# A change to a kernel

A Trainium2 kernel in raw Bass. Each change is traced through the code before it is run; then its result is given, and at the end why.

## The inputs

From the reference program:

~~~python
D_MODEL = 1024
BATCH = 1
SEQ = 512
DEPTH = 1
CHUNK = 64
Q_BLOCK = 128
N_MEM = 256
MIX_WIDTH = D_MODEL
FOX_WIDTH = MIX_WIDTH // 2
HGRN_WIDTH = MIX_WIDTH - FOX_WIDTH
FOX_HEAD_DIM = 64
FOX_HEADS = FOX_WIDTH // FOX_HEAD_DIM
HGRN_KEY_DIM = 128
HGRN_HEADS = HGRN_WIDTH // HGRN_KEY_DIM
HGRN_VAL_DIM = HGRN_WIDTH // HGRN_HEADS
X_HEADS = 4
X_HEAD_DIM = D_MODEL // X_HEADS
D_FF = 4 * D_MODEL
EPS = 1e-6
SPLITS = (FOX_WIDTH, FOX_WIDTH, FOX_WIDTH, FOX_HEADS, HGRN_WIDTH, HGRN_WIDTH, HGRN_WIDTH, HGRN_WIDTH)
IN_COLS = sum(SPLITS)
DEPTH_2 = 2
GRID_W = 64
POOL_WINDOWS = (2, 4, 8, 16)
N_POOL_GROUPS = 4
POOL_GROUP_DIM = D_MODEL // 8
POOL_DIM = N_POOL_GROUPS * POOL_GROUP_DIM
ATT_HEADS = 8
ATT_KV_HEADS = 2
ATT_HEAD_DIM = D_MODEL // 16
ATT_Q_DIM = ATT_HEADS * ATT_HEAD_DIM
ATT_KV_DIM = ATT_KV_HEADS * ATT_HEAD_DIM
ROPE_THETA = 10000.0
EVEN_IN_DIM = POOL_DIM + ATT_Q_DIM + 2 * ATT_KV_DIM
EVEN_MIX_DIM = POOL_DIM + ATT_Q_DIM
MLSTM_HEADS = 8
CONV_K = 5
def setup_inputs(seed=0):
    out = dict(first_inputs(seed))
    for name, value in second_inputs(seed + 1).items():
        if name != "x":
            out[name + "_2"] = value
    return out
def setup_inputs(seed=0):
    import zlib
    import numpy as np
    out = dict(_drawn_inputs(seed))
    spreads = {}
    factors = {'norm_mix_g': 3.332,
     'hgrn_lb_logits': 8.0,
     'hgrn_norm_g': 6.187,
     'norm_x_g': 8.0,
     'norm_mem_g': 8.0,
     'norm_ff_g': 2.985,
     'ev_b_pool_2': 6.106,
     'ev_q_gain_2': 8.0,
     'ev_k_gain_2': 8.0,
     'od_conv_b_2': 25.502}
    for name, (base, spread) in spreads.items():
        noise = np.random.default_rng([zlib.crc32(name.encode()), seed]).standard_normal(out[name].shape)
        drawn = base * np.exp(spread * noise) if base else spread * noise
        out[name] = __import__('jax').numpy.asarray(drawn.astype(out[name].dtype))
    for name, factor in factors.items():
        out[name] = (out[name] * factor).astype(out[name].dtype)
    return out
~~~

## The kernel

This version passes the check below. Parts that the changes do not touch are left out, as marked.

~~~python
from contextlib import ExitStack
import numpy as np
import concourse.bass as bass
from concourse import mybir
F32 = mybir.dt.float32
F32R = mybir.dt.float32r
BF16 = mybir.dt.bfloat16
U32 = mybir.dt.uint32
ALU = mybir.AluOpType
ACT = mybir.ActivationFunctionType
AX = mybir.AxisListType.X
P = 128
D = 1024
S = 512
KC = D // P
TB = S // P
M_MEM = 256
EPS = 1e-6
UC = 256
FF1 = 4096
FF2 = 2816
FOX_H, FOX_D = 8, 64
HG_H = 4
# ... lines 24 to 35 left out
def plan():
    units = []
    def add(w, k0, kc, c0, cols, blocks=2):
        units.append((w, k0, kc, c0, cols, blocks))
# ... lines 40 to 42 left out
    stage("in")
    for c0 in (0, 256, 512, 768):
        add("w_in", 0, KC, c0, UC)
    add("w_in", 0, KC, 1536, P, 1)
# ... lines 47 to 54 stand in the diff
    stage("xq")
    for c0 in range(0, D, UC):
        add("w_xq", 0, KC, c0, UC)
    stage("xo")
    for c0 in range(0, D, UC):
        add("w_xo", 0, KC, c0, UC)
    stage("ff1")
    for g in range(FF1 // D):
        for c0 in range(g * D, (g + 1) * D, UC):
            add("w1", 0, KC, c0, UC)
        for c0 in range(0, D, UC):
            add("w2", g * KC, KC, c0, UC)
    stage("ev_in")
    for c0 in (1024, 512, 768, 0, 256):
        add("ev_w_in_2", 0, KC, c0, UC)
    stage("ev_out")
    for c0 in range(0, D, UC):
        add("ev_w_out_2", 0, KC, c0, UC)
    for layer in range(2):
# ... lines 74 to 84 left out
        for g0 in range(0, FF2, D):
# ... lines 86 to 88 left out
            for c0 in range(0, D, UC):
                add(f"ffn_w2_2.{layer}", g0 // P, min(g0 + D, FF2) // P - g0 // P, c0, UC)
    stage("end")
    return units, at
UNITS, AT = plan()
N_UNITS = len(UNITS)
BLOCK0 = [sum(u[5] for u in UNITS[:n]) for n in range(N_UNITS + 1)]
BY_ACT = [u[0].startswith("ffn_w1") for u in UNITS for _ in range(u[5])]
TAKEN = [sum(not x for x in BY_ACT[:b]) for b in range(len(BY_ACT) + 1)]
# ... lines 98 to 110 stand in the diff
                      ("ff1_u", 32), ("ev_norm", 8), ("ev_mix", 8), ("ff2_0_norm", 8), ("ff2_0_u", 22),
                      ("od_norm", 8), ("od_mix", 8), ("ff2_1_norm", 8), ("ff2_1_u", 22)):
    Q0[_name] = _q
    _q += _count
ATT = {
    "fox": dict(heads=FOX_H, step0=0, pv0=0, pvh=1, q0=Q0["mix"], col0=0),
# ... lines 117 to 140 left out
def add(i, count):
    return count if i is None else i + count
# ... lines 143 to 149 left out
def bass_block_pair(nc, a, out):
    BASE = 16512
    top = [0]
    def place(name, shape, dt, offset=None):
        size = int(np.prod(shape[1:])) * (2 if dt == BF16 else 4)
        if offset is None:
            offset = top[0]
            top[0] += -(-size // 32) * 32
        return nc.alloc_sbuf_tensor_at(name, shape, dt, offset=BASE + offset), offset
    raw = [place(f"raw{i}", [P, KC, UC], F32)[0] for i in range(2)]
    wH = [place(f"wH{i}", [P, KC, UC], F32R)[0] for i in range(2)]
    wL = [place(f"wL{i}", [P, KC, UC], F32R)[0] for i in range(2)]
    xT = place("xT", [P, KC, S], F32)[0]
    hnH, HN = place("hnH", [P, KC, S], F32R)
    hnL = place("hnL", [P, KC, S], F32R)[0]
    uH, UHOFF = place("uH", [P, KC, S], F32R)
    uL, ULOFF = place("uL", [P, KC, S], F32R)
# ... lines 167 to 174 left out
    T, TOFF = [], []
# ... lines 176 to 191 left out
    AR = top[0]
    assert BASE + AR + 57600 <= 229344, AR
    ident = cst[:, C_IDENT, :]
    ones = cst[:, C_ONES, :]
    eps = small[:, 0:1]
# ... lines 197 to 205 left out
    mstat = small[:, 56:64]
    mden = small[:, 64:72]
    hstat = small[:, 72:104]
    hrs = small[:, 104:136]
# ... lines 210 to 227 left out
    gg = place("gg", [P, HG_H, S], F32, AR + 49152)[0]
    pr = [place(f"pr{i}", [P, S], F32, HN + (26624 if i == 3 else 2048 * i))[0] for i in range(PR_RING)]
    pT = [place(f"pT{i}", [P, TB, S], F32, HN + 6144 + 8192 * i)[0] for i in range(2)]
    fpr = R + [ssum, gsum]
    fpT = [place(f"fpT{i}", [P, S], F32, ULOFF + 8192 + 2048 * i)[0] for i in range(4)]
    fbc = T
    frows = nc.dram_tensor("frows", [FOX_H, S], F32, kind="Internal").ap()
    fz = place("fz", [FOX_H, S], F32, TOFF[0])[0]
    frow = [place(f"frow{i}", [FOX_H, S], F32, o)[0] for i, o in enumerate((SQOFF[0], SQOFF[1], TOFF[1]))]
# ... lines 237 to 243 stand in the diff
    kd = place("kd", [P, S], F32, HN + 18432)[0]
    eb = place("eb", [P, S], F32, HN + 20480)[0]
    ed = place("ed", [P, S], F32, HN + 22528)[0]
    kdT = place("kdT", [P, 3, P], F32, HN + 24576)[0]
    st = place("st", [P, 3, P], F32, HN + 26112)[0]
# ... lines 249 to 259 stand in the diff
    adacc = [place(f"adacc{i}", [P, UC], F32, AR + 8192 * ADA_RING + 1024 * i)[0] for i in range(2)]
    pu = place("pu", [P, 4, S + 24], F32, AR)[0]
    evq = place("evq", [P, 5, S], F32, AR + 8704)[0]
    evv = place("evv", [P, TB, P], F32, AR + 18944)[0]
    evf = R[0]
    kdup = place("kdup", [P, 2, S], F32, AR + 20992)[0]
    cosb = place("cosb", [P, S], F32, AR + 25088)[0]
    sinb = place("sinb", [P, S], F32, AR + 27136)[0]
    icnt = place("icnt", [P, 4, S], F32, AR + 29184)[0]
# ... lines 269 to 302 left out
    with ExitStack() as ctx:
        ps = [ctx.enter_context(nc.psum_tensor(f"ps{i}", [P, S], F32)) for i in range(8)]
# ... lines 305 to 308 left out
        blk_done = sem("blk_done")
        blk_taken = sem("blk_taken")
        op_t, op_hi, op_lo = sem("op_t"), sem("op_hi"), sem("op_lo")
# ... lines 312 to 317 left out
        astep = sem("astep")
        gstep = sem("gstep")
        sc_done, mx_done, ex_done, pn_done, tp_done, pt_done, pv_done = (
            sem("sc_done"), sem("mx_done"), sem("ex_done"), sem("pn_done"), sem("tp_done"), sem("pt_done"), sem("pv_done"))
# ... lines 322 to 325 left out
        h_d, h_e, h_q, h_k, h_pl, h_at = sem("h_d"), sem("h_e"), sem("h_q"), sem("h_k"), sem("h_pl"), sem("h_at")
        h_eb, h_qb, h_kd, h_kt, h_kts, h_sp, h_st, h_o, h_os = (
            sem("h_eb"), sem("h_qb"), sem("h_kd"), sem("h_kt"), sem("h_kts"), sem("h_sp"), sem("h_st"), sem("h_o"), sem("h_os"))
        h_sq, h_sum, h_rs, h_t, h_inv, h_bc = sem("h_sq"), sem("h_sum"), sem("h_rs"), sem("h_t"), sem("h_inv"), sem("h_bc")
        mem_in, m_root, m_n, m_tr, m_t = sem("mem_in"), sem("m_root"), sem("m_n"), sem("m_tr"), sem("m_t")
# ... lines 331 to 356 left out
        def _(sp):
            def load(n, value=None, src=None):
                w, k0, kc, c0, c, _ = UNITS[n]
                if n >= 2:
                    sp.wait_ge(w_lo, halves((n if value is None else value) - 1))
                if src is None:
                    src = weight_view(w)[:, k0:k0 + kc, c0:c0 + c]
                sp.dma_start(raw[n % 2][:, 0:kc, 0:c], src).then_inc(raw_in[n % 2], 16)
            def loads(first, last):
                for n in range(first, last):
                    load(n)
# ... lines 368 to 380 left out
            for name, r0 in (("ev_q_gain_2", V_QG), ("ev_k_gain_2", V_KG)):
                for half in range(2):
                    sp.dma_start(vrow[r0:r0 + 1, half * 64:half * 64 + 64], a[name][0:1, :]).then_inc(vec_in, 16)
# ... lines 384 to 386 left out
            def gates_everywhere(h):
                if h >= 2:
                    sp.wait_ge(mx_done, TB * (h - 1))
                sp.dma_start(fbc[h % 2][:], frows[h:h + 1, :].to_broadcast([P, S])).then_inc(f_bc[h % 2], 16)
            loads(0, FOX_UNIT + 2)
# ... lines 392 to 396 left out
            for h in range(2, FOX_H):
                load(FOX_UNIT + h)
                gates_everywhere(h)
# ... lines 400 to 409 stand in the diff
                adav = a["ada_w_2"][layer].rearrange("(k p) n -> p k n", p=P)
                sp.dma_start(adaw[m % ADA_RING][:], adav[:, :, bass.ds(i * (group * UC) + m * UC, UC)]).then_inc(
                    ada_in[m % ADA_RING], 16)
            n0 = AT["ff1"][0]
            w1v, w2v = weight_view("w1"), weight_view("w2")
            sp.wait_ge(op_lo, Q0["x_att"] + 8)
# ... lines 416 to 443 left out
            sp.wait_ge(op_lo, Q0["ev_mix"] + 8)
            gated_ffn(0)
            loads(AT["od_in"][0], AT["od_in"][0] + 2)
            sp.wait_ge(op_lo, Q0["od_norm"] + 8)
            sp.dma_start(hgain[:], a["od_head_gain_2"].rearrange("o h v -> o (h v)").to_broadcast([P, D])).then_inc(gain_in, 16)
# ... lines 449 to 469 left out
        def _(pool):
            def low(n, value=None):
                _, _, kc, _, c, _ = UNITS[n]
                pool.wait_ge(w_hi, (n if value is None else value) + 1)
                for k0, k1 in ((0, kc // 2), (kc // 2, kc)):
                    nc.gpsimd.tensor_tensor(wL[n % 2][:, k0:k1, 0:c], raw[n % 2][:, k0:k1, 0:c],
                                            wH[n % 2][:, k0:k1, 0:c].bitcast(F32), ALU.subtract).then_inc(w_lo, 1)
            def lows(first, last):
                for n in range(first, last):
                    low(n)
            def second_low(name, n, value=None):
                pool.wait_ge(inv_done, NORMS[name] + 1)
                low(n, value)
            lows(0, AT["out"][0] + 1)
            v = 0
            for h in range(HG_H):
                for l, L in enumerate(HG_LEVELS):
                    pool.wait_ge(h_e, v + 1)
# ... lines 488 to 499 stand in the diff
                    if u == 1:
                        second_low("ff1", n0 + u, i * 8 + (n0 + u))
                    else:
                        low(n0 + u, i * 8 + (n0 + u))
            n = AT["ev_in"][0]
            low(n)
            pool.wait_ge(e_inv, 1)
            lows(n + 1, AT["ev_out"][0] + 1)
            pool.wait_ge(ev_in, 64)
            g = 0
            for grp, w in enumerate(WINDOWS):
                pool.wait_ge(blk_taken, TAKEN[BLOCK0[AT["ev_in"][0]] + 7 + grp])
                src, half = pu[:, grp, :], 1
                for lev in range(grp + 1):
# ... lines 514 to 517 left out
                    nc.gpsimd.tensor_tensor(dst[:, 0:n_out], src[:, 0:n_out], src[:, half:half + n_out], ALU.add).then_inc(gstep, 1)
                    g += 1
                    src, half = dst[:], 2 * half
# ... lines 521 to 569 left out
        def _(act):
            acts = [0]
            def chain(ins):
                acts[0] += 1
                ins.then_inc(astep, 1)
                act.wait_ge(astep, acts[0])
            def high(n, i=None, du=0, db=0):
                if n >= N_UNITS:
                    return
                _, _, kc, _, c, _ = UNITS[n]
                act.wait_ge(raw_in[n % 2], add(None if i is None else i * (8 * du), 16 * (n // 2 + 1)))
                if n >= 2:
                    act.wait_ge(blk_done, add(None if i is None else i * db, BLOCK0[n - 1]))
                nc.scalar.activation(wH[n % 2][:, 0:kc, 0:c], raw[n % 2][:, 0:kc, 0:c], ACT.Copy).then_inc(w_hi, 1)
            def squares(name, b, js, gain=None):
                for j in js:
                    act.wait_ge(blk_taken, TAKEN[b + j + 1])
                    for g in range(1 if gain is None else 2):
                        q = SQ0[name] + (j if gain is None else 2 * j + g)
                        if q >= 2:
                            act.wait_ge(sq_added, q - 1)
                        scale = gain(j) if g else 1.0
                        nc.scalar.activation(sq[q % 2][:], xT[:, j, :], ACT.Square, scale=scale).then_inc(sq_done, 1)
# ... lines 593 to 599 left out
            def roots(name):
                act.wait_ge(sum_done, NORMS[name])
                act.wait_ge(inv_done, NORMS[name])
                nc.scalar.activation(root, ps[6][:, 0:4], ACT.Sqrt, bias=eps, scale=1.0 / D).then_inc(root_done, 1)
            def high_op(q, dstH, src, wait, bias=None):
                act.wait_ge(*wait)
                if bias is None:
                    nc.scalar.activation(dstH, src, ACT.Copy).then_inc(op_hi, 1)
                else:
                    nc.scalar.activation(dstH, src, ACT.Identity, bias=bias).then_inc(op_hi, 1)
# ... lines 610 to 618 left out
            def attention(kind):
# ... lines 620 to 622 left out
                for s in range(ns + 7):
                    g = c["step0"] + s
                    if s < ns:
                        i = s % TB
                        act.wait_ge(mx_done, g + 1)
                        act.wait_ge(tp_done, g - PR_RING + 1)
                        m = g % PR_RING
                        nc.scalar.activation(pr[m][:, 0:width], ps[4 + g % 2][:, 0:width], ACT.Exp, bias=nmax[:, m:m + 1],
                                             accum_out=rsum[:, m:m + 1]).then_inc(ex_done, 1)
# ... lines 632 to 641 left out
                    for o in outputs(kind, s - 5):
                        act.wait_ge(pv_done, c["pv0"] + (o + 1 if kind == "cross" else 2 * o + 2))
                        nc.scalar.activation(uH[:, c["col0"] + o, :], ps[o % 2][:], ACT.Copy).then_inc(op_hi, 1)
            def fox_attention():
                ns = FOX_H * TB
                for s in range(ns + 7):
                    if s < ns:
                        m, w = s % PR_RING, (s % TB + 1) * P
                        act.wait_ge(mx_done, s + 1)
                        nc.scalar.activation(fpr[m][:, 0:w], fpr[m][:, 0:w], ACT.Exp, bias=nmax[:, m:m + 1],
                                             accum_out=rsum[:, m:m + 1]).then_inc(ex_done, 1)
# ... lines 653 to 661 left out
                    if s == 10:
                        act.wait_ge(blk_taken, TAKEN[FOX_FILL[0] + 4])
# ... lines 664 to 669 left out
                    if s == 27:
                        act.wait_ge(blk_taken, TAKEN[FOX_FILL[0] + 12])
                        nc.scalar.activation(gq[:], gq[:], ACT.Silu).then_inc(h_act, 1)
                    for o in outputs("fox", s - 5):
                        act.wait_ge(pv_done, 2 * o + 2)
                        nc.scalar.activation(uH[:, o, :], ps[o % 2][:], ACT.Copy).then_inc(op_hi, 1)
# ... lines 676 to 679 left out
            nc.scalar.activation(root, msq, ACT.Sqrt, bias=eps, scale=1.0 / D).then_inc(root_done, 1)
# ... lines 681 to 686 left out
            for u in range(FOX_UNIT):
                high(u + 1)
                if u == 5:
                    act.wait_ge(blk_taken, TAKEN[BLOCK0[5]])
                    chain(nc.scalar.activation(frow[1][:], fz[:], ACT.Abs))
                    chain(nc.scalar.activation(frow[1][:], frow[1][:], ACT.Exp, scale=-1.0))
                    nc.scalar.activation(frow[1][:], frow[1][:], ACT.Ln, bias=ones[0:FOX_H, 0:1]).then_inc(f_l, 1)
            fox_attention()
            act.wait_ge(blk_taken, TAKEN[FOX_FILL[1]])
            nc.scalar.activation(gg[:], gg[:], ACT.Silu).then_inc(h_act, 1)
            nc.scalar.preload_act_table_set("natural_log_exp_and_others")
            v = 0
            for h in range(HG_H):
                for l, L in enumerate(HG_LEVELS):
                    act.wait_ge(h_d, v + 1)
                    z = dd[v % HG_RING][:]
# ... lines 703 to 708 stand in the diff
                    if l == 2:
                        if h:
                            act.wait_ge(h_qb, h)
# ... lines 712 to 719 left out
            hr = dd[0:HG_H]
            act.wait_ge(h_o, HG_H)
            nc.scalar.activation(ho[:, HG_H - 1, :], ps[(HG_H - 1) % 2][:], ACT.Copy).then_inc(h_os, 1)
            act.wait_ge(h_pl, 8 * HG_H)
            for h in range(HG_H):
# ... lines 725 to 750 stand in the diff
            high(n + 2)
            roots("x")
            for u in range(2, 8):
                high(n + u + 1)
# ... lines 755 to 757 left out
            for n in range(*ranges("xq")):
                high(n + 1)
# ... lines 760 to 766 left out
            def squared_relu(i, last=False):
                for u in range(8):
                    if u < 4:
                        for c in range(2):
                            act.wait_ge(blk_done, i * 16 + (b0 + 2 * u + c + 1))
                            act.wait_ge(blk_taken, i * 16 + (t0 + 2 * u + c - 1))
# ... lines 773 to 777 left out
                    if u < 4:
                        for c in range(2):
                            act.wait_ge(blk_taken, i * 16 + (t0 + 2 * u + c + 1))
                            nc.scalar.activation(uH[:, 2 * u + c, :], T[(q0 + c) % 2][:], ACT.Copy).then_inc(op_hi, 1)
# ... lines 782 to 787 left out
            nc.scalar.activation(root, nt1, ACT.Sqrt).then_inc(e_root, 1)
# ... lines 789 to 791 left out
            def head_norm_square(p):
                j = HEAD_ORDER[p]
                act.wait_ge(blk_taken, b + (p + 2 if p else 1))
                nc.scalar.activation(gs[:, j, :], evq[:, j, :], ACT.Square).then_inc(g_sq, 1)
            def head_norm_roots(ps_):
# ... lines 797 to 799 left out
                for p in ps_:
                    nc.scalar.activation(gs[:, HEAD_ORDER[p], :], gs[:, HEAD_ORDER[p], :], ACT.Exp, scale=-0.5).then_inc(g_rs, 1)
# ... lines 802 to 821 left out
            def gated_ffn(layer):
# ... lines 823 to 826 left out
                def pair(p, i=None):
# ... lines 828 to 830 left out
                    for c in range(2):
                        act.wait_ge(blk_done, add(None if i is None else i * 24, b + c + 1))
                        act.wait_ge(blk_taken, add(taken, TAKEN[b] - 1 + c))
                        nc.scalar.activation(R[c][:], ps[(b + c) % 4][:], ACT.Silu).then_inc(silu_done, 1)
                    high(n + 2, i, 12, 24)
                    for c in range(2):
                        act.wait_ge(blk_taken, add(taken, TAKEN[b + 2 + c + 1]))
                        nc.scalar.activation(uH[:, 2 * p + c, :], T[(q0 + c) % 2][:], ACT.Copy).then_inc(op_hi, 1)
# ... lines 839 to 862 left out
            def output_gate(u):
                act.wait_ge(blk_taken, TAKEN[BLOCK0[n + 5 + u] + 2])
# ... lines 865 to 905 left out
            for h in range(ML_H):
                for d in range(2):
# ... lines 908 to 911 left out
                    for j in range(TB):
                        lo, hi = (j * P, S) if d == 0 else (0, (j + 1) * P)
                        row = h + 32 * d
                        nc.scalar.activation(wt[s % 4][j][:], bcr[s % BC_RING][:, lo:hi], ACT.Exp,
                                             bias=ccol[:, j, row:row + 1]).then_inc(l_w, 1)
# ... lines 917 to 937 left out
        def _(dve):
            steps = [0]
            def chain(ins):
                steps[0] += 1
                ins.then_inc(dstep, 1)
                dve.wait_ge(dstep, steps[0])
            def norm_add(name, j, twice=False):
                for g in range(2 if twice else 1):
                    q = SQ0[name] + (2 * j + g if twice else j)
                    acc = (ssum, gsum)[g]
                    if j == 0 and g == 0:
                        dve.wait_ge(sum_done, NORMS[name] - 1)
                    dve.wait_ge(sq_done, q + 1)
                    if j == 0:
                        nc.vector.tensor_copy(acc[:], sq[q % 2][:]).then_inc(sq_added, 1)
                    else:
                        dve.wait_ge(sq_added, q)
                        nc.vector.tensor_tensor(acc[:], acc[:], sq[q % 2][:], ALU.add).then_inc(sq_added, 1)
# ... lines 956 to 985 left out
            def normed_steps(name, gain, q0, shift=None, bank=4):
                dve.wait_ge(bc_done, NORMS[name] + 1)
                def low(j):
                    low_op(q0 + j, hnL[:, j, :], T[(q0 + j) % 2][:], hnH[:, j, :], None if shift is None else shift(j))
# ... lines 990 to 1020 left out
            def attention(kind):
# ... lines 1022 to 1024 left out
                for s in range(ns + 8):
                    g = c["step0"] + s
                    if s < ns:
# ... lines 1028 to 1031 left out
                        nc.vector.tensor_scalar(nmax[:, m:m + 1], nmraw[:, m:m + 1], -1.0, None, ALU.mult).then_inc(mx_done, 1)
# ... lines 1033 to 1039 left out
            def fox_attention(beside):
                ns = FOX_H * TB
                for s in range(ns + 8):
                    if s < ns:
# ... lines 1044 to 1050 left out
                        nc.vector.tensor_scalar(nmax[:, m:m + 1], nmraw[:, m:m + 1], -1.0, None, ALU.mult).then_inc(mx_done, 1)
# ... lines 1052 to 1059 left out
            nc.vector.memset(eps, EPS).then_inc(setup_d, 1)
            dve.wait_ge(cst_in, 16)
            nc.vector.tensor_copy(identb[:], ident).then_inc(setup_d, 1)
            nc.vector.tensor_copy(causalb[:], cst[:, C_CAUSAL, :]).then_inc(setup_d, 1)
            for j in range(KC):
                dve.wait_ge(x_tr, j + 1)
                nc.vector.tensor_copy(xT[:, j, :], ps[6 + j % 2][:]).then_inc(x_cols, 1)
# ... lines 1067 to 1096 left out
            dve.wait_ge(blk_done, b + 9)
            nc.vector.tensor_scalar(fz[:], ps[(b + 8) % 4][0:FOX_H, :], fbias[0:FOX_H, :], None, ALU.add).then_inc(blk_taken, 1)
# ... lines 1099 to 1109 left out
            def recurrence_inputs(s):
                if s % 2 == 1 and 3 <= s < 35:
                    x = (s - 3) // 2
                    bb, c = FOX_FILL[0] + x, x % 4
# ... lines 1114 to 1146 left out
            def level_scores(e):
                h, l = e // 8, e % 8
                dve.wait_ge(h_pl, e + 1)
                if e:
                    dve.wait_ge(h_at, e)
                if l == 0 and h >= 2:
# ... lines 1153 to 1159 stand in the diff
                    part = ps[7][:, c * P:(c + 1) * P]
                    if c == 0:
                        nc.vector.tensor_copy(st[:, 0, :], part).then_inc(h_st, 1)
                    else:
# ... lines 1164 to 1169 stand in the diff
            for h in range(HG_H):
                for l in range(len(HG_LEVELS)):
                    level_exponent(v + 2)
                    level_q(v)
# ... lines 1174 to 1177 left out
                    if l == 0 and h:
                        level_scores(8 * h - 2)
                        level_scores(8 * h - 1)
# ... lines 1181 to 1186 stand in the diff
                            dve.wait_ge(h_kd, h)
                        x = gb[:, h, :].rearrange("p (c t) -> p c t", c=TB)
                        nc.vector.tensor_tensor(ed[:].rearrange("p (c t) -> p c t", c=TB), x[:, :, P - 1:P].to_broadcast([P, TB, P]),
                                                x, ALU.subtract).then_inc(h_t, 1)
                    if l == 3:
                        dve.wait_ge(h_eb, 2 * h + 1)
                        nc.vector.tensor_tensor(qb[:], gq[:, h, :], eb[:], ALU.mult).then_inc(h_qb, 1)
# ... lines 1194 to 1199 stand in the diff
                chain(nc.vector.scalar_tensor_tensor(out=gg[:, h, :], in0=ho[:, h, :], scalar=cols[:, V_HG:V_HG + 1],
                                                     in1=gg[:, h, :], op0=ALU.mult, op1=ALU.mult))
            dve.wait_ge(h_rs, 1)
            chain(nc.vector.tensor_scalar(hstat[:, 16:32], ps[4][:, 0:16], 1.0 / P, EPS, ALU.mult, ALU.add))
            chain(nc.vector.reciprocal(hrs[:, 0:16], hstat[:, 0:16]))
            newton(hrs[:, 0:16], hstat[:, 16:32], hrs[:, 16:32]).then_inc(h_inv, 1)
            for h in range(HG_H):
                dve.wait_ge(h_bc, h + 1)
                if h >= 2:
                    dve.wait_ge(op_lo, Q0["mix"] + 4 + h - 1)
                nc.vector.tensor_tensor(T[h % 2][:], ps[(5, 6, 7, 2)[h]][:], gg[:, h, :], ALU.mult).then_inc(op_t, 1)
                low_op(Q0["mix"] + 4 + h, uL[:, 4 + h, :], T[h % 2][:], uH[:, 4 + h, :])
            n, b = AT["out"]
            def memory_chunk(j):
                dve.wait_ge(m_tr, j + 1)
                if j >= 2:
                    dve.wait_ge(op_lo, Q0["mem"] + j - 1)
# ... lines 1217 to 1238 stand in the diff
            steps_x = normed_steps("x", col(V_X), Q0["x_norm"])
            for u in range(8):
                for c in range(2):
                    bb = b + 2 * u + c
                    if u < 4:
                        take(bb, xk[:, 2 * u + c, :], ps[bb % 4][:, 0:M_MEM])
                    else:
                        take(bb, xv[:, c, (u - 4) * UC:(u - 3) * UC], ps[bb % 4][:, 0:UC])
# ... lines 1247 to 1278 left out
            def plus_one(layer):
                done = (4, 7)[layer]
                dve.wait_ge(mod_done, done)
                half = slice(48 * layer, 48 * layer + 48)
                nc.vector.tensor_scalar(modp[:, half], mod[:, half], 1.0, None, ALU.add).then_inc(mod_done, 1)
                dve.wait_ge(mod_done, done + 1)
            def hidden(u, i):
                for c in range(2):
                    b, q = b0 + 2 * u + c, q0 + 2 * u + c
                    dve.wait_ge(relu_done, i * 8 + (2 * u + c + 1))
                    dve.wait_ge(op_lo, i * 8 + (q - 1))
                    nc.vector.scalar_tensor_tensor(out=T[q % 2][:], in0=ps[b % 4][:], scalar=0.0, in1=R[c][:],
                                                   op0=ALU.max, op1=ALU.mult).then_inc(blk_taken, 1)
                for c in range(2):
                    q = q0 + 2 * u + c
                    dve.wait_ge(op_hi, i * 8 + (q + 1))
                    nc.vector.tensor_tensor(uL[:, 2 * u + c, :], T[q % 2][:], uH[:, 2 * u + c, :].bitcast(F32),
                                            ALU.subtract).then_inc(op_lo, 1)
# ... lines 1297 to 1340 left out
            def rotate(p):
# ... lines 1342 to 1345 left out
                nc.vector.tensor_tensor(evq[:, j, :], evq[:, j, :], T[p % 2][:], ALU.add).then_inc(g_roped, 1)
# ... lines 1347 to 1552 left out
            for o in range(2 * TB):
                tb, half = o // 2, o % 2
# ... lines 1555 to 1557 left out
        def _(pe):
            def bank_free(b, taken=None, silus=None):
                if b < 4:
                    return
                p = last_in_bank(b)
                if BY_ACT[p]:
                    pe.wait_ge(silu_done, add(silus, SILUS[p + 1]))
                else:
                    pe.wait_ge(blk_taken, add(taken, TAKEN[p + 1]))
            def parts(out_ap, wa, xa, first, last):
                (wh, wl), (xh, xl) = wa, xa
                nc.tensor.matmul(out_ap, wh, xh, start=first, stop=False)
                nc.tensor.matmul(out_ap, wh, xl, start=False, stop=False)
                return nc.tensor.matmul(out_ap, wl, xh, start=False, stop=last)
            def unit_ready(n, units=None):
                pe.wait_ge(w_hi, add(units, n + 1))
                pe.wait_ge(w_lo, add(None if units is None else halves(units), halves(n) + 1))
            def unit_whole(n, units=None):
                pe.wait_ge(w_lo, add(None if units is None else halves(units), halves(n + 1)))
            def feature_unit(n, xh, xl, tokens=S, need=None, i=None, du=0, dt=0, ds=0, beside=None, between=None):
                units, taken, silus = (None,) * 3 if i is None else (i * du, i * dt, i * ds)
                unit_ready(n, units)
                kc = UNITS[n][2]
                blocks = range(UNITS[n][5])
                def chunk(c, k):
                    cs = slice(c * P, (c + 1) * P)
                    ins = parts(ps[(BLOCK0[n] + c) % 4][:, 0:tokens], (wH[n % 2][:, k, cs], wL[n % 2][:, k, cs]),
                                (xh[:, k, :], xl[:, k, :]), k == 0, k == kc - 1)
                    if k == kc - 1:
                        ins.then_inc(blk_done, 1)
                if need is None:
                    for c in blocks:
                        if c and between is not None:
                            between()
                        bank_free(BLOCK0[n] + c, taken, silus)
                        for k in range(kc):
                            if c == 0 and k == kc // 2:
                                unit_whole(n, units)
                            chunk(c, k)
                else:
                    for c in blocks:
                        bank_free(BLOCK0[n] + c, taken, silus)
                    for k in range(kc):
                        if beside is not None:
                            beside(k)
                        pe.wait_ge(op_lo, need(k))
                        if k == kc // 2:
                            unit_whole(n, units)
                        for c in blocks:
                            chunk(c, k)
# ... lines 1608 to 1627 left out
            def broadcast(src, bank):
                for tb in range(TB):
                    ins = nc.tensor.matmul(ps[bank][:, tb * P:(tb + 1) * P], src[:, tb:tb + 1].to_broadcast([P, P]), ident,
                                           start=True, stop=True)
                return ins
# ... lines 1633 to 1638 left out
            def chunks_of(q0):
                return lambda k: q0 + k + 1
            def all_chunks_of(q0):
                return lambda k: q0 + KC
            def attention(kind):
# ... lines 1644 to 1657 left out
                def values(h):
                    hp = (h % 2) * 64
                    pe.wait_ge(pt_done, c["step0"] + TB * h + TB)
                    if kind == "cross":
                        for cc in range(2):
                            if h:
                                pe.wait_ge(op_lo, c["q0"] + 2 * (h - 1) + cc + 1)
# ... lines 1665 to 1669 left out
                    if h % 2 == 0 and h >= 4:
                        pe.wait_ge(op_lo, c["q0"] + h // 2 - 1)
# ... lines 1672 to 1702 left out
            nc.tensor.transpose(ps[5][:, 0:V_ROWS], vrow[0:V_ROWS, :], ident[0:V_ROWS, 0:V_ROWS]).then_inc(vec_tr, 1)
            nc.tensor.transpose(ps[5][:, 128:224], brow[0:96, :], ident[0:96, 0:96]).then_inc(vec_tr, 1)
# ... lines 1705 to 1711 left out
            def recurrence_units():
                for u in range(FOX_UNIT, AT["out"][0]):
                    unit_ready(u)
                    unit_whole(u)
                    for c in range(2):
                        b = BLOCK0[u] + c
                        bank_free(b)
                        for k in range(2 * KC if u in (9, 10) else KC):
# ... lines 1720 to 1727 left out
                            else:
                                cs = slice(c * P, (c + 1) * P)
# ... lines 1730 to 1732 left out
                            if last:
                                ins.then_inc(blk_done, 1)
                            if end:
                                yield
            def fox_attention():
                ns = FOX_H * TB
                beside = recurrence_units()
                pe.wait_ge(blk_taken, TAKEN[FOX_FILL[0]])
                for s in range(ns + 4):
                    if s < ns:
# ... lines 1743 to 1745 left out
                        if s >= 2:
                            pe.wait_ge(mx_done, s - 1)
# ... lines 1748 to 1760 left out
                    if 0 <= t < ns:
# ... lines 1762 to 1764 left out
                        if i == 0 and h % 2 == 0 and h >= 4:
                            pe.wait_ge(op_lo, Q0["mix"] + h // 2 - 1)
# ... lines 1767 to 1774 left out
            def head_out(h):
                pe.wait_ge(h_at, 8 * h + 8)
# ... lines 1777 to 1780 left out
                for c in range(TB):
                    cs = slice(c * P, (c + 1) * P)
                    hv = slice(h * P, (h + 1) * P)
                    ins = nc.tensor.matmul(ps[h % 2][:, cs], gi[:, c, hv], at_[h % 2][:, c, :], start=True, stop=(c == 0))
# ... lines 1785 to 1790 stand in the diff
                    e = 8 * h + l
# ... lines 1792 to 1806 stand in the diff
                        pe.wait_ge(h_kd, h + 1)
                        if h:
                            pe.wait_ge(h_kts, h)
                        for c in range(3):
                            ins = nc.tensor.transpose(ps[6][:, c * P:(c + 1) * P], kd[:, c * P:(c + 1) * P], ident)
                        ins.then_inc(h_kt, 1)
                    if l == 6:
# ... lines 1814 to 1816 left out
                        hv = slice(h * P, (h + 1) * P)
                        for c in range(3):
                            ins = nc.tensor.matmul(ps[7][:, c * P:(c + 1) * P], kdT[:, c, :], gi[:, c, hv], start=True, stop=True)
# ... lines 1820 to 1825 stand in the diff
                    ins = nc.tensor.matmul(ps[4][:, 4 * h + tb:4 * h + tb + 1], hr[h][:, tb * P:(tb + 1) * P], ones[:, 0:1],
                                           start=True, stop=True)
                ins.then_inc(h_sum, 1)
# ... lines 1829 to 1847 stand in the diff
                    feature_unit(n + u, memH, memL, M_MEM, need=chunks_of(Q0["mem"]) if u == 0 else None)
                else:
                    token_unit(n + u, memH, memL, ((0,), (1,)))
# ... lines 1851 to 1854 left out
            for u, n in enumerate(range(*ranges("xq"))):
                feature_unit(n, hnH, hnL, need=chunks_of(Q0["x_norm"]) if u == 0 else None)
# ... lines 1857 to 1884 left out
            broadcast(msq, 5).then_inc(bc_done, 1)
# ... lines 1886 to 1910 left out
            pe.wait_ge(blk_taken, TAKEN[BLOCK0[n] + 2])
# ... lines 1912 to 1919 left out
            pe.wait_ge(blk_taken, TAKEN[BLOCK0[AT["ev_out"][0]]])
            attention("grid")
            for j in range(4):
                pe.wait_ge(p_done, j + 1)
                if j >= 2:
                    pe.wait_ge(op_lo, Q0["ev_mix"] + 4 + j - 1)
# ... lines 1926 to 1953 left out
            for u in range(5, 10):
                token_unit(n + u, hnH, hnL)
                if u == 5:
                    pe.wait_ge(blk_taken, TAKEN[BLOCK0[n + 4] + 1])
# ... lines 1958 to 1988 left out
            def out_rows(h, d):
# ... lines 1990 to 1994 left out
                for i in range(TB):
                    dst = ps[6 + i // 2][:, (i % 2) * 129:(i % 2) * 129 + 129]
                    js = range(0, i + 1) if d == 0 else range(i, TB)
# ... lines 1998 to 2025 left out
            beside = values_beside()
# ... lines 2027 to 2042 left out
            for u, n in enumerate(range(*ranges("od_out"))):
                feature_unit(n, uH, uL, need=chunks_of(Q0["od_mix"]) if u == 0 else None,
                             beside=transposes_beside if u == 0 else None)
# ... lines 2046 to 2048 left out
            for o in range(2 * TB):
                tb, half = o // 2, o % 2
# ... lines 2051 to 2055 left out
def constants():
# ... lines 2057 to 2059 left out
    half = np.arange(P) // 64
# ... lines 2061 to 2106 left out
~~~

## The check

Each version is built for the chip and then run in the instruction-level simulator with its race detector on. The run must end, and the outputs must be finite and agree with the reference within bounds. A version can fail by a data race, a semaphore race, a deadlock, NaN or inf, wrong values, a read of memory that it has not written, or a refusal by the build. The simulator fills memory that was never written with NaN and refuses most reads of bytes that still belong to an earlier tile.

## Change 1, to the kernel above

~~~diff
--- before.py
+++ after.py
@@ -47,8 +47,9 @@
     for c0 in (1024, 1280, 2056, 2312, 2568, 2824, 1544, 1800, 3080, 3336):
         add("w_in", 0, KC, c0, UC)
     stage("out")
-    for c0 in range(0, D, UC):
-        add("w_out", 0, KC, c0, UC)
+    for k0 in (0, KC // 2):
+        for c0 in range(0, D, UC):
+            add("w_out", k0, KC // 2, c0, UC)
     stage("xkv")
     for c0 in range(0, 2 * D, UC):
         add("w_xkv", 0, KC, c0, UC)
@@ -98,13 +99,16 @@
 SILUS = [sum(x for x in BY_ACT[:b]) for b in range(len(BY_ACT) + 1)]
 FOX_UNIT = 7
 FOX_FILL = (BLOCK0[FOX_UNIT], BLOCK0[AT["out"][0]])
+OUT_FILL = (BLOCK0[AT["out"][0]], BLOCK0[AT["out"][0] + 4])
 V_FILL = (BLOCK0[AT["od_in"][0] + 10], BLOCK0[AT["od_in"][0] + 13])
 def bank(b):
     if FOX_FILL[0] <= b < FOX_FILL[1]:
         return 2 + b % 2
+    if OUT_FILL[0] <= b < OUT_FILL[1]:
+        return 4 + b % 2
     return 4 + b % 2 if V_FILL[0] <= b < V_FILL[1] else b % 4
 def last_in_bank(b):
-    return b - 2 if FOX_FILL[0] <= b < FOX_FILL[1] or V_FILL[0] + 2 <= b < V_FILL[1] else b - 4
+    return b - 2 if FOX_FILL[0] <= b < OUT_FILL[1] or V_FILL[0] + 2 <= b < V_FILL[1] else b - 4
 Q0 = {}
 _q = 0
 for _name, _count in (("mix_norm", 8), ("mix", 8), ("mem", 8), ("x_norm", 8), ("x_att", 8), ("ff1_norm", 8),
@@ -237,7 +241,7 @@
     gb = place("gb", [P, HG_H, S], F32, UHOFF + 8192)[0]
     lnf = gg
     lvl = place("lvl", [P, 8, P], F32, AR + 8192)[0]
-    ho = place("ho", [P, HG_H, S], F32, AR + 12288)[0]
+    ho = place("ho", [P, HG_H, S], F32, AR)[0]
     dd = R + [place(f"dd{i}", [P, S], F32, HN + 2048 * i)[0] for i in range(HG_RING - 2)]
     at_ = [place(f"at{i}", [P, TB, P], F32, HN + 12288 + 2048 * i)[0] for i in range(2)]
     qb = place("qb", [P, S], F32, HN + 16384)[0]
@@ -249,11 +253,11 @@
     rmask = place("rmask", [P, S], F32, SQOFF[1])[0]
     memH = place("memH", [P, KC, M_MEM], F32R, AR)[0]
     memL = place("memL", [P, KC, M_MEM], F32R, AR + 8192)[0]
-    mtok = place("mtok", [P, 2, D], F32, AR + 49152)[0]
+    mtok = place("mtok", [P, 2, D], F32, AR + 16384)[0]
     xk = place("xk", [P, KC, M_MEM], F32, AR + 16384)[0]
     xv = place("xv", [P, 2, D], F32, AR + 24576)[0]
     xq = place("xq", [P, KC, S], F32, AR + 32768)[0]
-    mdump = place("mdump", [P, D], F32, HN)[0]
+    mdump = place("mdump", [P, D], F32, AR + 12288)[0]
     xdump = place("xdump", [P, D], F32, AR + 20480)[0]
     mT = [place(f"mT{i}", [P, M_MEM], F32, ROFF[i])[0] for i in range(2)]
     adaw = [place(f"adaw{i}", [P, KC, UC], F32, AR + 8192 * i)[0] for i in range(ADA_RING)]
@@ -400,10 +404,10 @@
             load(AT["out"][0])
             sp.wait_ge(op_lo, Q0["mix"] + 4)
             sp.dma_start(lvl[:], a["levels"].rearrange("l s t -> s l t")).then_inc(lvl_in, 16)
-            sp.wait_ge(op_lo, Q0["mix"] + 8)
+            load(AT["out"][0] + 1)
             for mb in range(2):
                 sp.dma_start(mtok[:, mb, :], a["mem"][0, mb * P:(mb + 1) * P, :]).then_inc(mem_in, 16)
-            loads(AT["out"][0] + 1, AT["ff1"][0])
+            loads(AT["out"][0] + 2, AT["ff1"][0])
             def load_ada(layer, i, m):
                 group = ADA_GROUP[layer]
                 sp.wait_ge(ada_acc, i * group + (24 * layer + m + 1))
@@ -488,12 +492,14 @@
                     z = early(dd[v % HG_RING][:], L)
                     nc.gpsimd.tensor_tensor(z, early(gk[:, h, :], L), z, ALU.mult).then_inc(h_k, 1)
                     v += 1
+                    if l == 2:
+                        low(AT["out"][0] + 1 + h)
                     if l == 3:
                         pool.wait_ge(h_eb, 2 * h + 2)
                         if h:
                             pool.wait_ge(h_kt, h)
                         nc.gpsimd.tensor_tensor(kd[:], gk[:, h, :], ed[:], ALU.mult).then_inc(h_kd, 1)
-            lows(AT["out"][0] + 1, AT["ff1"][0])
+            lows(AT["out"][0] + 5, AT["ff1"][0])
             n0 = AT["ff1"][0]
             with pool.Fori(0, 4) as i:
                 for u in range(8):
@@ -703,6 +709,12 @@
                     nc.scalar.activation(early(z, L), early(z, L), ACT.Exp, scale=-1.0)
                     nc.scalar.activation(late(z, L), late(z, L), ACT.Exp).then_inc(h_e, 1)
                     v += 1
+                    if l == 1:
+                        high(AT["out"][0] + 1 + h)
+                    if l == 5 and h in (1, 2):
+                        act.wait_ge(mem_in, 32)
+                        nc.scalar.activation(mdump[:], mtok[:, h - 1, :], ACT.Square, accum_out=mstat[:, h - 1:h]).then_inc(astep, 1)
+                        acts[0] += 1
                     if l == 3 and h:
                         act.wait_ge(h_o, h)
                         nc.scalar.activation(ho[:, h - 1, :], ps[(h - 1) % 2][:], ACT.Copy).then_inc(h_os, 1)
@@ -725,26 +737,27 @@
                 act.wait_ge(h_os, h + 1)
                 nc.scalar.activation(hr[h][:], ho[:, h, :], ACT.Square).then_inc(h_sq, 1)
             nc.scalar.activation(warm, eps, ACT.Sqrt)
+            act.wait_ge(astep, acts[0])
+            nc.scalar.activation(mstat[:, 4:6], mstat[:, 0:2], ACT.Sqrt, bias=eps, scale=1.0 / D).then_inc(m_root, 1)
             act.wait_ge(h_sum, HG_H)
             nc.scalar.activation(hstat[:, 0:16], ps[4][:, 0:16], ACT.Sqrt, bias=eps, scale=1.0 / P).then_inc(h_rs, 1)
             for h in range(HG_H):
                 tq[0] += 1
                 high_op(Q0["mix"] + 4 + h, uH[:, 4 + h, :], T[h % 2][:], (op_t, tq[0]))
-            n = AT["out"][0]
+            n = AT["out"][0] + 4
             high(n + 1)
-            act.wait_ge(mem_in, 32)
-            for mb in range(2):
-                chain(nc.scalar.activation(mdump[:], mtok[:, mb, :], ACT.Square, accum_out=mstat[:, mb:mb + 1]))
-            nc.scalar.activation(mstat[:, 4:6], mstat[:, 0:2], ACT.Sqrt, bias=eps, scale=1.0 / D).then_inc(m_root, 1)
+            def memory_high(js):
+                for j in js:
+                    high_op(Q0["mem"] + j, memH[:, j, :], mT[j % 2][:], (m_t, j + 1))
+            memory_high(range(0, 4))
             high(n + 2)
-            for half in range(2):
-                high(n + 3 + half)
-                for j in range(4 * half, 4 * half + 4):
-                    high_op(Q0["mem"] + j, memH[:, j, :], mT[j % 2][:], (m_t, j + 1))
-                squares("x", BLOCK0[n], range(2 * half, 2 * half + 2))
-            m = AT["xkv"][0]
+            memory_high(range(4, KC))
+            squares("x", BLOCK0[n], range(0, 2))
+            high(n + 3)
+            squares("x", BLOCK0[n], range(2, 4))
+            high(n + 4)
             squares("x", BLOCK0[n], range(4, 6))
-            high(m + 1)
+            high(n + 5)
             squares("x", BLOCK0[n], range(6, KC))
             nc.scalar.activation(warm, eps, ACT.Sqrt)
             n = AT["xkv"][0]
@@ -1153,7 +1166,7 @@
                     dve.wait_ge(h_o, h - 1)
                 nc.vector.copy_predicated(at_[h % 2][:],
                                           lvl[:, l, :].bitcast(U32).rearrange("p (a c) -> p a c", a=1).to_broadcast([P, TB, P]),
-                                          ps[2 + e % 4][:].rearrange("p (c t) -> p c t", c=TB)).then_inc(h_at, 1)
+                                          ps[2 + e % 2][:].rearrange("p (c t) -> p c t", c=TB)).then_inc(h_at, 1)
             def states(h):
                 dve.wait_ge(h_sp, h + 1)
                 for c in range(3):
@@ -1164,6 +1177,10 @@
                         dve.wait_ge(h_st, 3 * h + c)
                         nc.vector.scalar_tensor_tensor(out=st[:, c, :], in0=st[:, c - 1, :], scalar=eb[:, c * P + P - 1:c * P + P],
                                                        in1=part, op0=ALU.mult, op1=ALU.add).then_inc(h_st, 1)
+            def residual_beside(j):
+                bb = OUT_FILL[0] + j
+                dve.wait_ge(blk_done, bb + 1)
+                nc.vector.tensor_tensor(xT[:, j, :], ps[bank(bb)][:], xT[:, j, :], ALU.add).then_inc(blk_taken, 1)
             level_exponent(0)
             level_exponent(1)
             v = 0
@@ -1181,6 +1198,10 @@
                         states(h - 1)
                     elif l:
                         level_scores(8 * h + l - 1)
+                    if l == 1 and h:
+                        residual_beside(2 * h - 1)
+                    if l == 5:
+                        residual_beside(2 * h)
                     v += 1
                     if l == 1:
                         if h:
@@ -1194,6 +1215,7 @@
             level_scores(8 * HG_H - 2)
             level_scores(8 * HG_H - 1)
             states(HG_H - 1)
+            residual_beside(KC - 1)
             dve.wait_ge(h_act, 3)
             for h in range(HG_H):
                 dve.wait_ge(h_os, h + 1)
@@ -1217,22 +1239,19 @@
                 nc.vector.tensor_scalar(mT[j % 2][:], ps[4 + j % 4][:, 0:M_MEM], cols[:, V_MEM + j:V_MEM + j + 1], None,
                                         ALU.mult).then_inc(m_t, 1)
                 low_op(Q0["mem"] + j, memL[:, j, :], mT[j % 2][:], memH[:, j, :])
+            dve.wait_ge(m_root, 1)
+            chain(nc.vector.reciprocal(mstat[:, 2:4], mstat[:, 4:6]))
+            for mb in range(2):
+                nc.vector.tensor_scalar(mtok[:, mb, :], mtok[:, mb, :], mstat[:, 2 + mb:3 + mb], None, ALU.mult).then_inc(m_n, 1)
+            b = OUT_FILL[1]
             for j in range(KC):
                 residual(b + j, j)
-                if j == 1:
-                    dve.wait_ge(m_root, 1)
-                    chain(nc.vector.reciprocal(mstat[:, 2:4], mstat[:, 4:6]))
-                    for mb in range(2):
-                        nc.vector.tensor_scalar(mtok[:, mb, :], mtok[:, mb, :], mstat[:, 2 + mb:3 + mb], None, ALU.mult).then_inc(m_n, 1)
-                if j in (3, 5):
-                    for jj in range(2 * j - 6, 2 * j - 2):
+                if j in (1, 3):
+                    for jj in range(2 * j - 2, 2 * j + 2):
                         memory_chunk(jj)
-                if j in (3, 5):
-                    norm_add("x", j - 3)
-                    norm_add("x", j - 2)
-                if j == 6:
-                    norm_add("x", 4)
-                    norm_add("x", 5)
+                if j in (3, 5, 6):
+                    norm_add("x", {3: 0, 5: 2, 6: 4}[j])
+                    norm_add("x", {3: 1, 5: 3, 6: 5}[j])
             norm_add("x", 6)
             norm_add("x", 7)
             n, b = AT["xkv"]
@@ -1785,6 +1804,23 @@
                     if c:
                         ins = nc.tensor.matmul(ps[h % 2][:, cs], st[:, c - 1, :], qb[:, cs], start=False, stop=True)
                 ins.then_inc(h_o, 1)
+            def output_beside():
+                pe.wait_ge(mx_done, FOX_H * TB)
+                pe.wait_ge(op_lo, Q0["mix"] + 4)
+                for u in range(AT["out"][0], AT["out"][0] + 4):
+                    unit_ready(u)
+                    unit_whole(u)
+                    for c in range(2):
+                        b = BLOCK0[u] + c
+                        cs = slice(c * P, (c + 1) * P)
+                        bank_free(b)
+                        for k in range(KC // 2):
+                            ins = parts(ps[bank(b)][:], (wH[u % 2][:, k, cs], wL[u % 2][:, k, cs]), (uH[:, k, :], uL[:, k, :]),
+                                        k == 0, k == KC // 2 - 1)
+                            if k == KC // 2 - 1:
+                                ins.then_inc(blk_done, 1)
+                            yield
+            beside = output_beside()
             v = 0
             for h in range(HG_H):
                 for l in range(8):
@@ -1792,15 +1828,16 @@
                     if l < 7:
                         pe.wait_ge(h_q, v + 1)
                         pe.wait_ge(h_k, v + 1)
-                    if e >= 4:
-                        pe.wait_ge(h_at, e - 3)
+                    if e >= 2:
+                        pe.wait_ge(h_at, e - 1)
                     for c in range(TB):
                         cs = slice(c * P, (c + 1) * P)
                         z = dd[v % HG_RING][:, cs]
                         k_, q_ = (z, z) if l < 7 else (gk[:, h, cs], gq[:, h, cs])
-                        ins = nc.tensor.matmul(ps[2 + e % 4][:, cs], k_, q_, start=True, stop=True)
+                        ins = nc.tensor.matmul(ps[2 + e % 2][:, cs], k_, q_, start=True, stop=True)
                     ins.then_inc(h_pl, 1)
                     v += l < 7
+                    next(beside, None)
                     if l == 1 and h:
                         head_out(h - 1)
                     if l == 4:
@@ -1820,6 +1857,7 @@
                         ins.then_inc(h_sp, 1)
             head_out(HG_H - 1)
             hr = dd[0:HG_H]
+            pe.wait_ge(blk_taken, TAKEN[OUT_FILL[1]])
             for h in range(HG_H):
                 pe.wait_ge(h_sq, h + 1)
                 for tb in range(TB):
@@ -1829,19 +1867,17 @@
             pe.wait_ge(h_inv, 1)
             for h in range(HG_H):
                 broadcast(hrs[:, 4 * h:4 * h + 4], (5, 6, 7, 2)[h]).then_inc(h_bc, 1)
-            n = AT["out"][0]
-            feature_unit(n, uH, uL, need=all_chunks_of(Q0["mix"]))
-            for u in range(1, 4):
-                feature_unit(n + u, uH, uL)
-                if u == 3:
-                    break
-                pe.wait_ge(m_n, 2)
-                for j in range(4 * u - 4, 4 * u):
-                    if j >= 4:
-                        pe.wait_ge(op_lo, Q0["mem"] + j - 3)
-                    for mb in range(2):
-                        ins = nc.tensor.transpose(ps[4 + j % 4][:, mb * P:(mb + 1) * P], mtok[:, mb, j * P:(j + 1) * P], ident)
-                    ins.then_inc(m_tr, 1)
+            n = AT["out"][0] + 4
+            for u in range(4):
+                feature_unit(n + u, uH[:, KC // 2:KC, :], uL[:, KC // 2:KC, :], need=chunks_of(Q0["mix"] + 4) if u == 0 else None)
+                if u < 2:
+                    pe.wait_ge(m_n, 2)
+                    for j in range(4 * u, 4 * u + 4):
+                        if j >= 4:
+                            pe.wait_ge(op_lo, Q0["mem"] + j - 3)
+                        for mb in range(2):
+                            ins = nc.tensor.transpose(ps[4 + j % 4][:, mb * P:(mb + 1) * P], mtok[:, mb, j * P:(j + 1) * P], ident)
+                        ins.then_inc(m_tr, 1)
             n = AT["xkv"][0]
             for u in range(8):
                 if u < 4:
~~~

### Trace

1. Hunks in order:
- `plan()`: `w_out` becomes 8 units of kc=4, in two k passes.
- `OUT_FILL`, `bank`, `last_in_bank`: the first 4 out units go to banks 4/5 with predecessor b-2.
- `ho` to AR, `mtok` to AR+16384, `mdump` to AR+12288.
- SP: unit 1 of out and `mtok` load earlier, without `op_lo >= mix+8`.
- Pool: `low(AT["out"][0] + 1 + h)` inside the recurrence; the later `lows` start at +5.
- ACT: `high` and the memory squares move into the level loop (`astep`, `mstat`); `m_root` and `squares` are re-placed.
- DVE: level scores from `ps[2 + e % 2]`; new `residual_beside`; the memory work is re-placed.
- PE: `output_beside`; score banks 2/3 with `h_at`; a `blk_taken` wait before the `ps[4]` sums; the second out pass with `need=chunks_of(Q0["mix"] + 4)` and memory transposes after u=0 and u=1.

2. Numbers. Stage "in" has 4 units of 2 blocks, one of 1 block and 10 of 2, so AT["out"][0]=15 and BLOCK0[15]=8+1+20=29. BLOCK0[7]=13, so FOX_FILL=(13,29). OUT_FILL=(29, BLOCK0[19]=37). The second pass is units 19 to 22, blocks 37 to 44; xkv starts at unit 23, block 45.

3. Level score banks. Does a score matmul overwrite a bank still being read? Score e writes bank 2+e%2 after `h_at >= e-1`, meaning scores 0..e-2 have been consumed. e=2 waits for 1, e=31 for 30. The DVE read uses the same `2 + e % 2`. Closed by `pe.wait_ge(h_at, e - 1)`.

4. Banks 4/5 beside the recurrence. Could fox scores still be there? `output_beside` first waits `mx_done >= FOX_H * TB` (32), and the Exp reads `fpr` in SBUF. Block 29 has predecessor 27, and block 31 waits TAKEN[30], which includes 29 in the same bank 5. The `ps[4]` sums wait `blk_taken >= TAKEN[OUT_FILL[1]]`, covering block 36. This closes on those waits.

5. Deadlock beside the recurrence. One `next` per level, 4 per block, 8 per unit. h=0 trips e=0..3 finish block 29 and e=4..7 finish block 30. `residual_beside(0)` at h=0, l=5 needs `blk_done >= 30`, given after e=3; DVE by then has scored e=4. `residual_beside(1)` at h=1, l=1 needs 31, given after e=7; PE's e=7 needs only `h_at >= 6`, and DVE's h=1, l=0 consumes 6 and 7. Middle: `high(17)` at h=1, l=1 waits BLOCK0[16]=31, also after e=7. Last: `high(19)` at h=3, l=1 waits BLOCK0[18]=35, met after e=23. `low(16)` at h=0, l=2 follows `high(16)` at l=1; `load(16)` waits only for units up to 14 to be lowered. `load(17)` sits behind the `mtok` DMAs, which wait for nothing. `residual_beside(7)` follows `level_scores(31)`, and block 36 ends at e=31. No cycle appears.

6. SBUF placement. `ho` AR..+8192, `lvl` +8192..12288, `mdump` +12288..16384, `mtok` +16384..24576: mutually disjoint. `memH` at AR reuses `ho`: its first write needs `m_t`, issued after the DVE gating of `ho`, and ACT's own squares of `ho` feed that chain through `h_sum`, `h_rs`, `h_inv`. `mdump` is written only by ACT. The residents at AR+16384 before `mtok` are in left-out lines, so nothing is claimed there.

7. Memory statistics. ACT issues both accumulators with `astep` increments, then `act.wait_ge(astep, acts[0])` precedes the Sqrt. DVE waits `m_root` and scales `mtok`; PE waits `m_n >= 2`. The count is consistent, 2 columns each.

8. Second out pass, banks. `feature_unit` writes `ps[(BLOCK0[n] + c) % 4]`: for unit 19, block 37 in bank 1 and block 38 in bank 2. What last used bank 2? PE itself, just before: `broadcast(hrs[...], (5, 6, 7, 2)[h])`, so h=3 lands in bank 2. Its reader is DVE: `tensor_tensor(T[h % 2][:], ps[(5, 6, 7, 2)[h]][:], gg[:, h, :], ALU.mult)` at h=3.

9. Does any PE wait cover that read? `bank_free(38)` checks last_in_bank = 34, whose real bank is 4; its TAKEN count is already met by step 4's wait and says nothing of the broadcast. `unit_ready(19)` needs `w_hi` 20 and `w_lo` for unit 19's first half, supplied in the recurrence at h=3, l=1 and l=2. The op wait at k=0 is `need(0)` = Q0["mix"]+5: only head 0's low part. Then `for c in blocks: chunk(c, 0)` starts block 38 in bank 2 with start=True.

10. The removed line was `need=all_chunks_of(Q0["mix"])`, i.e. mix+8 before any chunk. That count comes after DVE's h=3 `op_lo`, hence after its read of bank 2. With mix+5, DVE still has h=1, h=2 and the h=3 multiply ahead; h=3 itself waits `op_lo >= mix+6`. `op_t` for h=3 is incremented, but PE does not wait on it. So PE's write into bank 2 and DVE's read of bank 2 have no order.

11. Could it be ordered indirectly? At k=1 the wait is mix+6, at k=2 mix+7 with `unit_whole`, at k=3 mix+8; all follow the k=0 write. Nothing holds k=0. The Trainium skill's PSUM page says TensorE writing and VectorE reading one bank and quadrant together is a collision, and that a bank must be guarded by semaphore. Even without overlap in time, head 3's scale would be replaced by a partial product.

12. Remaining: bank 1 (block 37) held head 3's output, read by the ACT copy before `h_os` and `h_sq`, which PE awaited; that closes. The memory transposes in banks 4 to 7 follow the whole unit 19, past mix+8, so the broadcasts in 5 to 7 are read by then.

13. Weighing: the one fault found is the unordered TensorE write of bank 2 against the VectorE read of head 3's broadcast, present on every schedule. Wrong values would follow from it, but the race detector should meet the unordered pair first. The forecast is a data race on PSUM.

Verdict before the run: it fails with a data race (chance of passing: 4 in 100).

### Result

The version failed with a data race.

~~~text
PsumBankConflict: PSUM bank conflict (core 0): DVE READ(ps2) and the earlier PE WRITE(ps2) both use PSUM bank 2, partitions 0-31, and nothing orders them: the earlier instruction is PE instruction #1470 and engine DVE is only synchronized with PE instructions through #1458.
Prior Instruction I-9441 :  PE Matmult out=[dt.float32@ps2_set:[[512, 128], [1, 512]]] in=[dt.float32r@uH_58_set+2560:[[4096, 128], [1, 512]], dt.float32r@wL1_54_set+384:[[2048, 128], [1, 128]]] start_tensor_calc=False stop_tensor_calc=False tile_size=(128, 128) tile_position=(0, 0) 
Current Instruction I-4471 : DVE TensorTensor wait:S[op_lo]>=14 out=[dt.float32@T1_69_set:[[512, 128], [1, 512]]] in=[dt.float32@ps2_set:[[512, 128], [1, 512]], dt.float32@gg_85_set+1536:[[2048, 128], [1, 512]]] op=AluOpType.mult  update:S[op_t]++1
~~~

## Trying a fix

Steps 8 to 11 found this: PE #1470 is a chunk of block 38 in `ps2`; the DVE multiply, waiting `op_lo` 14, reads the h=3 broadcast. That broadcast needs a bank outside the second pass. Bank 4 is free after `h_inv`, keeping `chunks_of`.

~~~diff
--- before.py
+++ after.py
@@ -1230,5 +1230,5 @@
                 if h >= 2:
                     dve.wait_ge(op_lo, Q0["mix"] + 4 + h - 1)
-                nc.vector.tensor_tensor(T[h % 2][:], ps[(5, 6, 7, 2)[h]][:], gg[:, h, :], ALU.mult).then_inc(op_t, 1)
+                nc.vector.tensor_tensor(T[h % 2][:], ps[(5, 6, 7, 4)[h]][:], gg[:, h, :], ALU.mult).then_inc(op_t, 1)
                 low_op(Q0["mix"] + 4 + h, uL[:, 4 + h, :], T[h % 2][:], uH[:, 4 + h, :])
             n, b = AT["out"]
@@ -1867,5 +1867,5 @@
             pe.wait_ge(h_inv, 1)
             for h in range(HG_H):
-                broadcast(hrs[:, 4 * h:4 * h + 4], (5, 6, 7, 2)[h]).then_inc(h_bc, 1)
+                broadcast(hrs[:, 4 * h:4 * h + 4], (5, 6, 7, 4)[h]).then_inc(h_bc, 1)
             n = AT["out"][0] + 4
             for u in range(4):
~~~

Unit 19 writes only banks 1 and 2, which no broadcast now uses. ACT reads the sums in bank 4 before `h_rs` and DVE reads them before `h_inv`, which PE awaits. The memory transpose into bank 4 follows mix+8, after the h=3 multiply. No count or space changes. The remaining risk is a fault that the first one hid, most likely `mtok` at AR+16384 over a resident placed in left-out lines. Chance of passing: 84 in 100.

The patched version passed the check.

The passing run confirms that no unordered access to the head 3 broadcast remains and that the counts close; the patched version was not run on a chip. The patch cures the fault: it removes the shared bank, adds no wait, and keeps the chunk-by-chunk start and the rest of the change. It gives up nothing that the code shows. Restoring `need=all_chunks_of(Q0["mix"])` would also order the accesses, but would give up that early start.

## Why change 1 failed

Before the change, `need=all_chunks_of(Q0["mix"])` held every chunk until `op_lo` 16, which DVE's head 3 reaches after its read, so bank 2 was safe.

The deciding rule comes from the message and the Trainium skill's PSUM page: accesses of two engines to one bank and quadrant must be ordered, and here both accesses cover all the partitions of bank 2. That page says colliding accesses raise an error and corrupt reads; by the code, even without overlap head 3's scale may be overwritten, so the result on a chip can be wrong (not run).

The trace in hindsight. The forecast was right. Steps 8 to 10 decided it: the bank of block 38, the reader at head 3, and the lowered `op_lo` count. The message names a k=1 matmul where the trace spoke of k=0; both lie in the same unordered run, and k=2 at count 15 does too. Step 6 left open what stood at AR+16384 before `mtok`, because those lines are left out; the repair did not touch it and the patched version passed the check, so that doubt closes for the simulator. The level-loop deadlock check of step 5 is borne out the same way.

To carry over. When a matmul's start is changed from waiting for all input chunks to waiting chunk by chunk, list every PSUM bank its first chunks write and check that a wait which remains orders the first write into each bank after the last read of it.
